# A change to a kernel

A Trainium2 kernel in Tile for eight cores. Each change is traced through the code before it is run; then its result is given, and at the end why.

## The inputs

From the reference program:

~~~python
D_MODEL = 1024
BATCH = 1
SEQ = 1024
DEPTH = 1
RET_HEADS = 4
RET_HD = 64
GDN_HEADS = 4
GDN_HD = 128
HG_HEADS = 4
HG_HD = 64
RET_W = RET_HEADS * RET_HD
GDN_W = GDN_HEADS * GDN_HD
HG_W = HG_HEADS * HG_HD
MIX_W = RET_W + GDN_W + HG_W
CHUNK = 64
CONV_W = 4
ROPE_BASE = 10000.0
N_GROUPS = 4
EXP_PER_GROUP = 8
N_EXPERTS = N_GROUPS * EXP_PER_GROUP
TOP_K = 2
D_EXPERT = 512
MOE_BLOCK = 256
EPS = 1e-6
_SPLITS = (RET_W,) * 4 + (GDN_W,) * 3 + (GDN_HEADS, GDN_HEADS, GDN_W) + (HG_W,) * 4
IN_W = sum(_SPLITS)
_SPLIT_IDX = tuple(int(v) for v in np.cumsum(_SPLITS)[:-1])
kernel_name = 'hybrid_ret_gdn_hgrn2_hmoe'
_drawn_inputs = setup_float32
def setup_float32(seed: int = 0) -> dict:
    key = jax.random.key(0)
    ks = jax.random.split(key, 20)
    f32 = jnp.float32
    def nrm(k, shape, scale):
        return jax.random.normal(k, shape, f32) * scale
    return {
        'x': nrm(ks[0], (BATCH, SEQ, D_MODEL), 1.0),
        'w_in': nrm(ks[1], (DEPTH, D_MODEL, IN_W), D_MODEL ** -0.5),
        'w_out': nrm(ks[2], (DEPTH, MIX_W, D_MODEL), MIX_W ** -0.5),
        'gdn_conv': nrm(ks[3], (DEPTH, CONV_W, 3 * GDN_W), CONV_W ** -0.5),
        'gdn_a_log': jnp.log(jax.random.uniform(ks[4], (DEPTH, GDN_HEADS), f32, 1.0, 16.0)),
        'gdn_dt_bias': nrm(ks[5], (DEPTH, GDN_HEADS), 0.5) - 2.0,
        'ret_norm': 1.0 + nrm(ks[6], (DEPTH, RET_W), 0.02),
        'gdn_norm': 1.0 + nrm(ks[7], (DEPTH, GDN_HD), 0.02),
        'hgrn_norm': 1.0 + nrm(ks[8], (DEPTH, HG_W), 0.02),
        'hgrn_lower_bounds': nrm(ks[9], (DEPTH, HG_W), 0.5),
        'attn_norm': 1.0 + nrm(ks[10], (DEPTH, D_MODEL), 0.02),
        'ffn_norm': 1.0 + nrm(ks[11], (DEPTH, D_MODEL), 0.02),
        'router_group': nrm(ks[12], (DEPTH, D_MODEL, N_GROUPS), D_MODEL ** -0.5),
        'router_expert': nrm(ks[13], (DEPTH, D_MODEL, N_EXPERTS), D_MODEL ** -0.5),
        'w_gate': nrm(ks[14], (DEPTH, N_EXPERTS, D_MODEL, D_EXPERT), D_MODEL ** -0.5),
        'w_up': nrm(ks[15], (DEPTH, N_EXPERTS, D_MODEL, D_EXPERT), D_MODEL ** -0.5),
        'w_down': nrm(ks[16], (DEPTH, N_EXPERTS, D_EXPERT, D_MODEL), D_EXPERT ** -0.5),
        'final_norm': 1.0 + nrm(ks[17], (D_MODEL,), 0.02),
    }
def setup_float32(seed=0):
    import zlib
    import numpy as np
    out = dict(_drawn_inputs(seed))
    spreads = {}
    factors = {'ret_norm': 16.064,
     'gdn_norm': 13.272,
     'hgrn_norm': 18.575,
     'final_norm': 8.275,
     'ffn_norm': 4.179}
    for name, (base, spread) in spreads.items():
        noise = np.random.default_rng([zlib.crc32(name.encode()), seed]).standard_normal(out[name].shape)
        drawn = base * np.exp(spread * noise) if base else spread * noise
        out[name] = jnp.asarray(drawn.astype(out[name].dtype))
    for name, factor in factors.items():
        out[name] = (out[name] * factor).astype(out[name].dtype)
    return out
def setup_inputs():
    return {k: jnp.asarray(v).astype(jnp.bfloat16) for k, v in setup_float32(0).items()}
~~~

## The kernel

This version passes the check below. Parts that the changes do not touch are left out, as marked.

~~~python
import math
import numpy as np
import ml_dtypes
import concourse.bass as bass
from concourse import mybir
from concourse.libnrt import PhysicalAddress, get_dma_mask_from_physical, logical_to_physical_core_id
from concourse.kernels.custom_comms.operand import DstId, remote_transfer
DT = mybir.dt
F32, F32R, BF, I32 = DT.float32, DT.float32r, DT.bfloat16, DT.int32
ACT = mybir.ActivationFunctionType
OP = mybir.AluOpType
AX = mybir.AxisListType
G8 = [list(range(8))]
EPS = 1e-6
NB = 4
CW = 1026
def input_shard_spec():
    ex = (None, ("core_a", "core_b", "hbm"), None, None)
    return {"w_gate": ex, "w_up": ex, "w_down": ex}
def _tables():
    s = np.arange(128)
    t = np.arange(128)
# ... lines 23 to 31 left out
    reset = np.tile((np.arange(512) % 32 != 0).astype(np.float32), (128, 1))
# ... lines 33 to 36 left out
    iota = np.tile(np.arange(128, dtype=np.float32), (128, 1))
    off = {}
    def pack(**parts):
        cols = 0
        for k, v in parts.items():
            off[k] = (cols, v.shape[1])
            cols += v.shape[1]
        return np.concatenate(list(parts.values()), 1)
# ... lines 45 to 47 left out
    for h in range(4):
# ... lines 49 to 54 left out
        gn = np.tile(np.exp(lg * 128 * np.arange(5))[None], (128, 1))
# ... lines 56 to 68 left out
def kernel(tc, ins, outs):
    _body(tc, ins, outs, None)
def _body(tc, ins, outs, probe):
# ... lines 72 to 81 left out
    NC_, NH, NV = const_np.shape[1], heads_np.shape[2], halves_np.shape[2]
    pid = sy.partition_id()
    h = pid & 3
    why = "core index is below 8"
    half = nc.s_assert_within(pid >> 2, 0, 1, skip_runtime_bounds_check_because=why)
    apid = a.partition_id()
    halfa = nc.s_assert_within(apid >> 2, 0, 1, skip_runtime_bounds_check_because=why)
    gpid = g.partition_id()
    hg = gpid & 3
    halfg = nc.s_assert_within(gpid >> 2, 0, 1, skip_runtime_bounds_check_because=why)
    st = ExitStack()
    P = st.enter_context(tc.sbuf_pool(name="main", bufs=1))
    D = st.enter_context(tc.tile_pool(name="dram", bufs=1, space=bass.MemoryType.DRAM))
    a_small = st.enter_context(tc.sbuf_pool(name="small", bufs=1))
    def cs(t, k, n=None):
        o, w = off[k]
        return t[:, o:o + (n or w)]
# ... lines 99 to 101 left out
    wo = P.tile([128, 4, 2, 1024], BF, name="wo")
    A = st.enter_context(tc.sbuf_pool(name="arena", bufs=1))
    M1_ctx = ExitStack()
    M1 = M1_ctx.enter_context(tc.sbuf_pool(name="mix1", bufs=1))
    Mx_ctx = ExitStack()
    M = Mx_ctx.enter_context(tc.sbuf_pool(name="mix", bufs=1))
    TM = Mx_ctx.enter_context(tc.sbuf_pool(name="tmp", bufs=3))
    xs = A.tile([128, 4, 1024], BF, name="xs", offset=32800)
    idb = P.tile([128, 3, 128], BF, name="idb")
    sy.dma_start(out=idb[:], in_=idb_d[:, :].rearrange("p (a b) -> p a b", a=3))
    for tt in range(4):
        e, hh = ((sy, half), (a, halfa))[tt % 2]
        e.dma_start(out=xs[:, tt, :], in_=x[0, bass.ds(hh * 512 + tt * 128, 128), :])
    rowa = a_small.tile([8, 128], BF, name="rowa")
    g.dma_start(out=rowa[:], in_=ins["attn_norm"][0, :].rearrange("(k p) -> k p", p=128))
    rows = a_small.tile([29, 128], BF, name="rows")
    g.memset(rows[:], 0.0)
    xh = a_small.tile([4, 1024], BF, name="xh")
    flag = P.tile([128, 1], F32, name="flag")
    g.dma_start(out=flag[:], in_=flag_d[bass.ds(halfg, 1), :].to_broadcast([128, 1]))
    g.dma_start(out=xh[:], in_=x[0, bass.ds(halfg * 508, 4), :])
    hp = P.tile([128, 2], BF, name="hp")
# ... lines 124 to 129 left out
    rrow = a_small.tile([1, 128], BF, name="rrow")
    g.dma_start(out=rrow[:, 0:64], in_=ins["ret_norm"][:, bass.ds(hg * 64, 64)])
    g.dma_start(out=rrow[:, 64:128], in_=ins["hgrn_norm"][:, bass.ds(hg * 64, 64)])
    W = A.tile([128, 8, CW], BF, name="W", offset=0)
# ... lines 134 to 137 left out
    K = P.tile([128, NC_], F32, name="K")
    sy.dma_start(out=K[:], in_=const_d[:, :])
    Kb = P.tile([128, constb_np.shape[1]], BF, name="Kb")
    sy.dma_start(out=Kb[:], in_=constb_d[:, :])
    KV = P.tile([128, NV], F32, name="KV")
    sy.dma_start(out=KV[0:64, :], in_=halves_d[bass.ds(half * 64, 64), :])
    KH = P.tile([128, NH], F32, name="KH")
    sy.dma_start(out=KH[:], in_=heads_d[bass.ds(h * 128, 128), :])
    wr = P.tile([128, 8, 36], BF, name="wr")
    xo = P.tile([128, 1024], BF, name="xo")
    wod = ins["w_out"]
    Ys = [D.tile([1024 + 512, 512], BF, name=f"Y{i}") for i in range(2)]
    hall = D.tile([8, 128, 1024], BF, name="hall")
    zt = P.tile([128, 1024], BF, name="zt")
    g.memset(zt[:], 0.0)
    def late_loads():
# ... lines 154 to 163 left out
        for e in range(2):
            w3[e] = (A.tile([128, 8, 512], BF, name=f"wg{e}", offset=e * 24576), A.tile([128, 8, 512], BF, name=f"wu{e}", offset=e * 24576 + 8192),
                     A.tile([128, 4, 1024], BF, name=f"wd{e}", offset=e * 24576 + 16384))
            load_expert(e)
    w3 = {}
    def load_expert(e):
        for t, n, k in zip(w3[e], ("w_gate", "w_up", "w_down"), (8, 8, 4)):
            src = ins[n][0, e].rearrange("(k p) f -> p k f", p=128)
            for i in range(4):
                sl = slice(i * k // 4, (i + 1) * k // 4)
                sy.dma_start(out=t[:, sl], in_=src[:, sl])
    ident = P.tile([128, 128], F32, name="identf")
    v.tensor_copy(ident[:], idb[:, 0, :])
    ident = ident[:]
    incl = cs(K, "incl")
    eps = P.tile([128, 4], F32, name="eps")
# ... lines 180 to 184 left out
    onesf = P.tile([128, 128], F32, name="onesf")
    v.memset(onesf[:], 1.0)
    onesr = P.tile([128, 128], F32R, name="onesr")
    v.tensor_copy(onesr[:], onesf[:])
    bones = P.tile([128, 128], F32, name="bones")
# ... lines 190 to 192 left out
    bonesr = P.tile([128, 128], F32R, name="bonesr")
    v.tensor_copy(bonesr[:], bones[:])
    PSctx = ExitStack()
    PS = PSctx.enter_context(tc.psum_pool(name="ps", bufs=3))
    PO = PSctx.enter_context(tc.psum_pool(name="po", bufs=1))
    def ps(shape=(128, 512), dt=F32, tag="g"):
        return PS.tile(list(shape), dt, name="ps" + tag, tag=tag)
    def ph_(shape=(128, 512), dt=F32):
        return ps(shape, dt, "h")
    def big(name, w=512, dt=F32):
        return M.tile([128, w], dt, name=name)
    def tmp(dt=F32, w=512, tag="t", p=128):
        return TM.tile([p, w], dt, name=tag, tag=tag, bufs={"t": 4, "cv": 3, "s2": 1, "u": 4}.get(tag, 2))
    def show(name, ap):
        if probe is not None:
            probe(nc, name, ap)
    sq = a_small.tile([128, 8], F32, name="sq")
    hi = A.tile([128, 8, 512], BF, name="xhi", offset=16416)
    lo = A.tile([128, 8, 512], BF, name="xlo", offset=24608)
    pr = ps((128, 32), BF)
    pe.transpose(pr[:, 0:8], rowa[:], idb[0:8, 0, 0:8])
    gc = P.tile([128, 32], F32, name="gc")
    v.tensor_copy(gc[:, 0:8], pr[:, 0:8])
    junk = A.tile([128, 1024], BF, name="junk", offset=40992)
    junkd = A.tile([128, 1024], BF, name="junkd", offset=43040)
# ... lines 218 to 222 left out
    for k in range(8):
        pt = ps((128, 512), BF, "gh"[k % 2])
        for tt in range(4):
            pe.transpose(pt[:, tt * 128:(tt + 1) * 128], xs[:, tt, k * 128:(k + 1) * 128], idb[:, 0, :])
        a.activation(hi[:, k, :], pt[:], ACT.Copy, scale=gc[:, k:k + 1])
        v.scalar_tensor_tensor(lo[:, k, :], pt[:], gc[:, k:k + 1], hi[:, k, :], op0=OP.mult, op1=OP.subtract)
    prr = ps((128, 32), BF)
    pe.transpose(prr[:, 0:29], rows[:], idb[0:29, 0, 0:29])
    pe.transpose(prr[:, 30:31], rrow[:], idb[0:1, 0, 0:1])
    v.tensor_copy(gc[:, 8:29], prr[:, 8:29])
    v.tensor_copy(gc[:, 30:31], prr[:, 30:31])
    rs = a_small.tile([128, 4], F32, name="rs")
    a.activation(rs[:], sq[:, 0:4], ACT.Ln, scale=1.0 / 1024, bias=eps_c)
    a.activation(rs[:], rs[:], ACT.Exp, scale=-0.5)
    xhf = M1.tile([4, 1024], F32, name="xhf", tag="craw")
    sqh = a_small.tile([4, 2], F32, name="sqh")
# ... lines 239 to 242 left out
    R = M1.tile([128, 512], F32, name="R")
# ... lines 244 to 251 left out
    hhi = a_small.tile([128, 8, 4], BF, name="hhi")
    hlo = a_small.tile([128, 8, 4], BF, name="hlo")
    hft = a_small.tile([128, 8, 4], F32, name="hft")
# ... lines 255 to 258 left out
    raw = M1.tile([128, 3, 516], F32, name="raw")
    def fproj(o, tag):
        p = PO.tile([128, 512], F32, name="pj" + tag, tag=tag) if tag[0] == "o" else ps(tag=tag)
        for k in range(8):
            pe.matmul(p[:], W[:, k, o:o + 128], hi[:, k, :], start=k == 0, stop=False)
            pe.matmul(p[:], W[:, k, o:o + 128], lo[:, k, :], start=False, stop=k == 7)
        return p
    vab = M1.tile([128, 4, 130], F32, name="vab")
    craw = M1.tile([128, 2, 512], F32, name="craw")
    def conv_in(i):
        p = fproj(i * 128, "g")
        v.tensor_tensor(raw[:, i, 3:515], p[:], R[:], op=OP.mult)
        p = ph_((128, 4))
        for k in range(8):
            pe.matmul(p[:], W[:, k, i * 128:(i + 1) * 128], hhi[:, k, :], start=k == 0, stop=False)
            pe.matmul(p[:], W[:, k, i * 128:(i + 1) * 128], hlo[:, k, :], start=False, stop=k == 7)
        v.tensor_copy(raw[:, i, 0:3], p[:, 1:4])
# ... lines 276 to 284 left out
    def silu(dst, src, gain=None, tag="t"):
        e = tmp(tag=tag)
        v.tensor_scalar(e[:], src, -80.0, None, op0=OP.max)
        a.activation(e[:], e[:], ACT.Exp, scale=-1.0)
        a.activation(e[:], e[:], ACT.Ln, bias=one_c)
        a.activation(e[:], e[:], ACT.Exp, scale=-1.0)
        if gain is None:
            v.tensor_tensor(dst, src, e[:], op=OP.mult)
        else:
            v.scalar_tensor_tensor(dst, src, gain, e[:], op0=OP.mult, op1=OP.mult)
    cq = {}
    def conv(i):
        c = tmp(tag="cv")
        a.activation(c[:], raw[:, i, 0:512], ACT.Copy, scale=gc[:, 16 + 4 * i:17 + 4 * i])
        for j in range(1, 4):
            if i < 2:
                v.scalar_tensor_tensor(c[:], raw[:, i, j:j + 512], gc[:, 16 + 4 * i + j:17 + 4 * i + j], c[:], op0=OP.mult, op1=OP.add)
            else:
                w_ = tmp()
                a.activation(w_[:], raw[:, i, j:j + 512], ACT.Copy, scale=gc[:, 16 + 4 * i + j:17 + 4 * i + j])
                g.tensor_tensor(c[:], c[:], w_[:], op=OP.add)
        silu(c[:], c[:])
        cq[i] = c
    kq = M.tile([128, 2, 512], F32, name="kq")
    def l2norm(i, dst):
        s2 = tmp(F32R, tag="s2")
        a.activation(s2[:], cq[i][:], ACT.Square)
        p = ps()
        pe.matmul(p[:], onesr[:], s2[:], start=True, stop=True)
        rr = tmp()
        a.activation(rr[:], p[:], ACT.Ln, bias=eps_c)
        if i == 0:
            a.activation(rr[:], rr[:], ACT.Exp, scale=-0.5, bias=lnq_c)
        else:
            a.activation(rr[:], rr[:], ACT.Exp, scale=-0.5)
        v.tensor_tensor(kq[:, dst, :], cq[i][:], rr[:], op=OP.mult)
# ... lines 321 to 324 left out
    sp = a_small.tile([128, 10, 4], F32, name="sp")
    spz, spa, spl = sp[:, 0:2, :], sp[:, 2:4, :], sp[:, 4:6, :]
    v.tensor_scalar(sp[:, 0, :], vab[:, :, 128], hp[:, 1:2], None, op0=OP.add)
    v.tensor_scalar(sp[:, 1, :], vab[:, :, 129], -1.0, None, op0=OP.mult)
    v.scalar_tensor_tensor(spa, spz, -1.0, spz, op0=OP.mult, op1=OP.max)
    a.activation(spl, spa, ACT.Exp, scale=-1.0)
    a.activation(spl, spl, ACT.Ln, bias=one_c)
    v.scalar_tensor_tensor(spa, spz, 0.0, spl, op0=OP.max, op1=OP.add)
    nea = a_small.tile([128, 1], F32, name="nea")
    a.activation(nea[:], hp[:, 0:1], ACT.Exp)
# ... lines 335 to 341 left out
    Gc = a_small.tile([128, 8], F32, name="Gc")
    v.tensor_copy(Gc[:], pg[:])
    ekd = a_small.tile([128, 4], F32, name="ekd")
    v.tensor_tensor(ekd[:], Gc[:, 4:8], Gc[:, 0:4], op=OP.subtract)
    a.activation(ekd[:], ekd[:], ACT.Exp)
    eGl = a_small.tile([128, 8], F32, name="eGl")
    a.activation(eGl[:], Gc[:], ACT.Exp)
    beg = a_small.tile([128, 4], F32, name="beg")
# ... lines 350 to 364 left out
    def m4(ap):
        return ap.unsqueeze(1).to_broadcast([128, 4, 128])
    def r4(ap):
        return ap.rearrange("p (a b) -> p a b", a=4)
    BG = tmp()
    v.tensor_tensor(BG[:], Df[:], pB[:], op=OP.mult)
    show("kq", kq[:].rearrange("p a b -> p (a b)"))
    AT = big("AT")
    kdq = M.tile([128, 4, 2, 128], F32, name="kdq")
# ... lines 374 to 384 left out
    rhs2 = M.tile([128, 4, 2, 128], F32, name="rhs2")
# ... lines 386 to 390 left out
    def c4(ap):
        return ap.unsqueeze(2).to_broadcast([128, 4, 128])
# ... lines 393 to 398 left out
    identr = P.tile([128, 128], F32R, name="identr")
    v.tensor_copy(identr[:], ident)
    TTf = M.tile([128, 512], F32, name="TTf")
    Ts = []
    def m2(ap):
        return ap.unsqueeze(1).to_broadcast([128, 2, 128])
    def r2(ap):
        return ap.rearrange("p (a b) -> p a b", a=2)
    def th(tag):
        return TM.tile([128, 256], F32R, name=tag, tag=tag, bufs=2)
    for hh in range(2):
        LT, T, TT = th(f"LT{hh}"), th(f"T{hh}"), th(f"TT{hh}")
# ... lines 411 to 419 left out
    for li in range(1, 7):
        for hh in range(2):
            T, TT = Ts[hh]
            LT = th(f"LT{hh}")
# ... lines 424 to 429 left out
            X = th(f"X{hh}")
# ... lines 431 to 445 left out
    TT = TTf
    uw = M.tile([128, 4, 2, 128], F32, name="uw", tag="kq")
# ... lines 448 to 455 left out
    PT = M.tile([128, 512], F32, name="PT", tag="GamT")
    QtT = M.tile([128, 512], F32, name="QtT", tag="AT")
# ... lines 458 to 469 left out
    SP = [None]
    fin = M.tile([128, 192], F32, name="fin")
    for n in range(4):
# ... lines 473 to 485 left out
        else:
            s_ = M.tile([128, 256], F32, name=f"SP{n}")
# ... lines 488 to 493 left out
    rot = M1.tile([64, 2, 512], F32, name="rot", tag="zraw")
    sy.dma_start(out=rot[0:32], in_=craw[32:64])
    a.dma_start(out=rot[32:64], in_=craw[0:32])
    qk = M.tile([128, 2, 512], F32, name="qkr")
    t1 = tmp(tag="u")
    for i in range(2):
        g.tensor_tensor(qk[0:64, i, :], craw[0:64, i, :], KV[0:64, 0:512], op=OP.mult)
        g.tensor_tensor(t1[0:64, :], rot[:, i, :], KV[0:64, 512:1024], op=OP.mult)
        g.tensor_tensor(qk[0:64, i, :], qk[0:64, i, :], t1[0:64, :], op=OP.add)
    B = slice(64, 128)
    t2, t3, t4 = tmp(tag="u"), big("gcum"), tmp(tag="u")
# ... lines 505 to 508 left out
    v.scalar_tensor_tensor(t4[B, :], hfv, 0.0, t2[B, :], op0=OP.min, op1=OP.subtract)
    v.tensor_scalar(t4[B, :], t4[B, :], -10.0, None, op0=OP.max)
    v.tensor_tensor_scan(t3[B, :], cs(Kb, "reset")[B, :], t4[B, :], 0.0, op0=OP.mult, op1=OP.add)
    v.scalar_tensor_tensor(t2[B, :], hfv, 0.0, t2[B, :], op0=OP.max, op1=OP.add)
    kg = qk[B, 1, :]
    a.activation(kg, t2[B, :], ACT.Exp, scale=-1.0)
    e = tmp(tag="u")
    v.tensor_scalar(e[B, :], craw[B, 0, :], -80.0, None, op0=OP.max)
    a.activation(e[B, :], e[B, :], ACT.Exp, scale=-1.0)
    a.activation(e[B, :], e[B, :], ACT.Ln, bias=one_c[B])
# ... lines 519 to 523 left out
    E = tmp(tag="u")
# ... lines 525 to 534 left out
    for lv in range(2):
        qab = M.tile([128, 2, 512], F32, name="qab")
# ... lines 537 to 545 left out
        for tt in range(4):
            sl = slice(tt * 128, tt * 128 + 128)
            pe.matmul(p[:, sl], qab[B, 1, sl], qab[B, 0, sl], start=True, stop=True)
        v.copy_predicated(r4(att[:]), m4(cs(K, ("m0", "m1")[lv])).bitcast(I32), r4(p[:]))
    gl = a_small.tile([128, 16], F32, name="gl")
    v.tensor_copy(gl[B, :], g32[:, :, 31])
# ... lines 552 to 557 left out
    egl = a_small.tile([128, 16], F32, name="egl")
    a.activation(egl[B, :], gl[B, :], ACT.Exp)
    cumg = a_small.tile([128, 17], F32, name="cumg")
    v.memset(cumg[B, 0:1], 0.0)
    v.tensor_tensor_scan(cumg[B, 1:17], onesf[B, 0:16], gl[B, :], 0.0, op0=OP.mult, op1=OP.add)
    Fm = a_small.tile([128, 16], F32, name="Fm")
    a.activation(Fm[B, :], cumg[B, 0:16], ACT.Exp)
# ... lines 565 to 573 left out
    bv = M.tile([128, 4, 320], F32, name="bv")
# ... lines 575 to 577 left out
    pc = ph_()
    for tt in range(4):
        sl = slice(tt * 128, tt * 128 + 128)
        pe.matmul(pc[:, sl], qk[0:64, 1, sl], qk[0:64, 0, sl], start=True, stop=True)
    sc = big("sc")
    v.tensor_tensor(r4(sc[:]), r4(pc[:]), m4(KH[:, 0:128]), op=OP.mult)
    S = M.tile([128, 16, 64], F32, name="S")
    v.memset(S[B, 0, :], 0.0)
    v.memset(S[0:64, 0, :], 0.0)
    for tt in range(4):
        p = ph_((128, 320))
        pe.matmul(p[:], kt[:, tt * 128:(tt + 1) * 128], bv[:, tt, :], start=True, stop=True)
        dst = S[0:64, tt + 1, :] if tt < 3 else fin[0:64, 128:192]
        v.scalar_tensor_tensor(dst, S[0:64, tt, :], KH[0:64, 769:770], p[0:64, 0:64], op0=OP.mult, op1=OP.add)
        for u in range(4):
            n = tt * 4 + u
            dst = S[B, n + 1, :] if n < 15 else fin[B, 128:192]
            v.scalar_tensor_tensor(dst, S[B, n, :], egl[B, n:n + 1], p[B, 64 + u * 64:128 + u * 64], op0=OP.mult, op1=OP.add)
    show("fin", fin[:])
    rec = M1.tile([128, 8, 192], F32, name="rec", tag="raw")
    with tc.collective(replica_groups=G8, shared_outs=[rec[:]], sems=1) as cc:
        (r_,) = cc.sems
        inc = cc.remote_dma_broadcast_einops(rec[:], fin[:], remote_sem=r_, repeat="R p f -> S p R f")
        cc.wait_inc(r_, inc, acquire=[rec[:]])
    zraw = M1.tile([128, 2, 512], F32, name="zraw", tag="zraw")
    for i in range(2):
        p = fproj(640 + 128 * i, ("oT", "oR")[i])
        v.tensor_tensor(zraw[:, i, :], p[:], R[:], op=OP.mult)
    late_loads()
    gz, gr = zraw[:, 0, :], zraw[:, 1, :]
    silu(gz, gz, gc[:, 28:29], tag="u")
    silu(gr, gr, gc[:, 30:31], tag="u")
    oT = PO.tile([128, 512], F32, name="oT", tag="oT")
    pe.matmul(oT[:], zt[:, 0:128], zt[:, 0:512], start=True, stop=False)
    pW = ps()
    Wx = M.tile([128, 512], F32, name="Wx", tag="eGrow")
    for n in range(4):
        sl = slice(n * 128, n * 128 + 128)
        pe.matmul(oT[:, sl], uw[:, n, 0, :], kdq[:, n, 1, :], start=False, stop=False)
        if n:
            pe.matmul(oT[:, sl], SP[n][:, 0:128], QtT[:, sl], start=False, stop=False)
            pe.matmul(pW[:, sl], SP[n][:, 128:256], QtT[:, sl], start=True, stop=True)
    a.activation(Wx[:, 0:128], QtT[:, 0:128], ACT.Copy)
    a.activation(Wx[:, 128:512], pW[:, 128:512], ACT.Copy)
    oR = PO.tile([128, 512], F32, name="oR", tag="oR")
    pe.matmul(oR[:], zt[:, 0:128], zt[:, 0:512], start=True, stop=False)
    for tt in range(4):
        sl = slice(tt * 128, tt * 128 + 128)
        pe.matmul(oR[0:64, sl], vab[:, tt, 0:64], sc[:, sl], start=False, stop=False)
        pe.matmul(oR[0:64, sl], S[0:64, tt, :], qe[0:64, sl], start=False, stop=False)
        pe.matmul(oR[B, sl], vab[:, tt, 64:128], att[:, sl], start=False, stop=False)
        for u in range(4):
            n = tt * 4 + u
            cl = slice(n * 32, n * 32 + 32)
            pe.matmul(oR[B, cl], S[B, n, :], qe[B, cl], start=False, stop=False)
    vp = v.partition_id()
    Sin = M.tile([128, 192], F32, name="Sin")
    v.tensor_scalar(Sin[:], rec[:, bass.ds(vp & 3, 1), :].rearrange("p a b -> p (a b)"), flag[:], None, op0=OP.mult)
    bd = M.tile([128, 128], F32, name="bd")
    g.memset(bd[:], 0.0)
    v.tensor_copy(bd[0:64, 0:64], Sin[0:64, 128:192])
    v.tensor_copy(bd[B, 64:128], Sin[B, 128:192])
    pe.matmul(oT[:], Sin[:, 0:128], Wx[:], start=False, stop=True)
    pe.matmul(oR[:], bd[:], qx[:], start=False, stop=True)
    snd = M1.tile([128, 8, 2, 2, 64], BF, name="snd", tag="craw")
    for i, (o, gate, on, hd) in enumerate(((oT, gz, onesr, 128), (oR, gr, bonesr, 64))):
        s2 = tmp(F32R, tag="s2")
        a.activation(s2[:], o[:], ACT.Square)
        p = ps()
        pe.matmul(p[:], on[:], s2[:], start=True, stop=True)
        rr = tmp()
        a.activation(rr[:], p[:], ACT.Ln, scale=1.0 / hd, bias=eps_c)
        a.activation(rr[:], rr[:], ACT.Exp, scale=-0.5)
        m = tmp()
        v.tensor_tensor(m[:], o[:], gate, op=OP.mult)
        v.tensor_tensor(m[:], m[:], rr[:], op=OP.mult)
        show("mixed%d" % i, m[:])
        mv = m[:].rearrange("p (s t) -> p s t", s=8)
        a.activation(snd[:, :, i, 0, :], mv, ACT.Copy)
        v.tensor_tensor(snd[:, :, i, 1, :], mv, snd[:, :, i, 0, :], op=OP.subtract)
    A2 = a_small
    rcv = A2.tile([128, 8, 2, 2, 64], BF, name="rcv")
    with tc.collective(replica_groups=G8, shared_outs=[rcv[:]], sems=1) as cc:
        (r_,) = cc.sems
        inc = cc.remote_dma_broadcast_einops(rcv[:].rearrange("p r a b t -> p r (a b t)"), snd[:].rearrange("p r a b t -> p r (a b t)"), remote_sem=r_, rearrange="R p S f -> S p R f")
        cc.wait_inc(r_, inc, acquire=[rcv[:]])
    Mx_ctx.close()
    M1_ctx.close()
    N_ctx = ExitStack()
    N = N_ctx.enter_context(tc.sbuf_pool(name="moe", bufs=1, reuse_waits="tile"))
    N2 = N_ctx.enter_context(tc.sbuf_pool(name="moe2", bufs=2, reuse_waits="tile"))
    for e in (2, 3):
        w3[e] = (N.tile([128, 8, 512], BF, name=f"wg{e}"), N.tile([128, 8, 512], BF, name=f"wu{e}"), N.tile([128, 4, 1024], BF, name=f"wd{e}"))
    ffb = N.tile([128, 1024], BF, name="ffb")
    sy.dma_start(out=ffb[:], in_=ins["ffn_norm"][:, :].to_broadcast([128, 1024]))
    load_expert(2)
    load_expert(3)
    fnb = N.tile([128, 1024], BF, name="fnb")
    sy.dma_start(out=fnb[:], in_=ins["final_norm"][:].unsqueeze(0).to_broadcast([128, 1024]))
    gwr = N.tile([128, 8, 36], F32, name="gwr")
    v.tensor_tensor(gwr[:], wr[:], gc[:, 8:16].unsqueeze(2).to_broadcast([128, 8, 36]), op=OP.mult)
    h1 = N.tile([128, 1024], F32, name="h1")
    hr = N.tile([128, 1024], BF, name="hr")
    h1T = N.tile([128, 8, 128], F32, name="h1T")
    sm = N.tile([128, 64], F32, name="sm")
    junk3 = N.tile([128, 1024], BF, name="junk3")
    Wd = N.tile([128, 40], F32, name="Wd")
    v.memset(Wd[:], 0.0)
    Wall = N.tile([128, 8, 40], F32, name="Wall")
    mx = N.tile([128, 4, 2, 2, 128], BF, name="mx")
    for hf_ in range(2):
        (v.tensor_copy if hf_ else a.copy)(mx[:, :, :, :, hf_ * 64:hf_ * 64 + 64].rearrange("p h a b t -> p (h a b) t"),
                                           rcv[:, hf_ * 4:hf_ * 4 + 4].rearrange("p h a b t -> p (h a b) t"))
    with tc.collective(replica_groups=G8, shared_outs=[Wall[:], hall[:]], sems=3) as cc:
        sems = list(cc.sems)
        incs = []
        for nh in range(2):
            p = ps()
            ns = slice(nh * 512, nh * 512 + 512)
            for c in range(16):
                hh, i, q = c // 4, (c // 2) % 2, c % 2
                pe.matmul(p[:], mx[:, hh, i, q, :], wo[:, hh, i, ns], start=c == 0, stop=c == 15)
            v.tensor_tensor(h1[:, ns], p[:], xo[:, ns], op=OP.add)
            v.tensor_tensor(hr[:, ns], h1[:, ns], ffb[:, ns], op=OP.mult)
            incs.append(cc.remote_dma_broadcast_einops(hall[:, :, ns], hr[:, ns], remote_sem=sems[nh], repeat="R p f -> S R p f"))
            a.activation(junk3[:, ns], h1[:, ns], ACT.Square, accum_out=sm[:, nh:nh + 1])
            p = ph_()
            for k in range(4):
                pe.transpose(p[:, k * 128:(k + 1) * 128], h1[:, (nh * 4 + k) * 128:(nh * 4 + k + 1) * 128], ident)
            a.activation(h1T[:, nh * 4:nh * 4 + 4, :].rearrange("p a b -> p (a b)"), p[:], ACT.Copy)
        show("h1", h1[:])
        pl = ps((128, 36))
        for k in range(8):
            pe.matmul(pl[:], h1T[:, k, :], gwr[:, k, :], start=k == 0, stop=k == 7)
        v.tensor_tensor(sm[:, 2:3], sm[:, 0:1], sm[:, 1:2], op=OP.add)
        rs2 = Wd[:, 32:33]
        a.activation(sm[:, 2:3], sm[:, 2:3], ACT.Ln, scale=1.0 / 1024, bias=eps_c)
        a.activation(rs2, sm[:, 2:3], ACT.Exp, scale=-0.5)
        lg = N.tile([128, 36], F32, name="lg")
        v.tensor_scalar(lg[:], pl[:], rs2, None, op0=OP.mult)
        show("lg", lg[:])
        gmx = sm[:, 3:4]
        v.tensor_reduce(gmx, lg[:, 0:4], axis=AX.X, op=OP.max)
        goh = sm[:, 4:8]
        v.tensor_scalar(goh, lg[:, 0:4], gmx, None, op0=OP.is_equal)
        gsc = sm[:, 40:44]
        v.tensor_tensor_scan(gsc, onesf[:, 0:4], goh, 0.0, op0=OP.mult, op1=OP.add)
        v.scalar_tensor_tensor(goh, gsc, 1.0, goh, op0=OP.is_equal, op1=OP.mult)
        ge = sm[:, 8:12]
        v.tensor_scalar(ge, lg[:, 0:4], gmx, None, op0=OP.subtract)
        gs = sm[:, 12:13]
        a.activation(ge, ge, ACT.Exp, accum_out=gs)
        msk = N.tile([128, 32], F32, name="msk")
        m48 = msk[:].rearrange("p (a b) -> p a b", b=8)
        v.tensor_scalar(sm[:, 36:40], goh, 1e30, -1e30, op0=OP.mult, op1=OP.add)
        v.tensor_tensor(m48, lg[:, 4:36].rearrange("p (a b) -> p a b", b=8), goh.unsqueeze(2).to_broadcast([128, 4, 8]), op=OP.mult)
        v.tensor_tensor(m48, m48, sm[:, 36:40].unsqueeze(2).to_broadcast([128, 4, 8]), op=OP.add)
        m8 = sm[:, 16:24]
        v.max(m8, msk[:])
        d21 = sm[:, 24:25]
        v.tensor_tensor(d21, sm[:, 17:18], sm[:, 16:17], op=OP.subtract)
        lastexp = a.activation(d21, d21, ACT.Exp)
        v.scalar_tensor_tensor(sm[:, 25:26], d21, 1.0, gs, op0=OP.add, op1=OP.mult)
        p12 = sm[:, 28:30]
        v.reciprocal(p12[:, 0:1], sm[:, 25:26])
        v.tensor_tensor(p12[:, 1:2], p12[:, 0:1], d21, op=OP.mult)
        Wt = N.tile([128, 2, 32], F32, name="Wt")
        for i in range(2):
            v.tensor_scalar(Wt[:, i, :], msk[:], sm[:, 16 + i:17 + i], p12[:, i:i + 1], op0=OP.is_equal, op1=OP.mult)
        v.tensor_tensor(Wd[:, 0:32], Wt[:, 0, :], Wt[:, 1, :], op=OP.add)
        show("Wd", Wd[:])
        incs.append(cc.remote_dma_broadcast_einops(Wall[:], Wd[:], remote_sem=sems[2], repeat="R p f -> S p R f"))
        for nh in range(2):
            cc.wait_inc(sems[nh], incs[nh], acquire=[hall[:, :, nh * 512:nh * 512 + 512]])
        cc.wait_inc(sems[2], incs[2], acquire=[Wall[:]])
    PSctx.close()
    def act_set_after(name, inst):
        pl_ = a.preload_act_table_set(name)
        tc.add_manual_dep(pl_.ins, inst.ins.name, mybir.DependencyInfo(mybir.DependencyClass.NoSync, mybir.DependencyReason.DATA), reason="table set order")
    act_set_after("silu_and_others", lastexp)
    P2ctx = ExitStack()
    Q = P2ctx.enter_context(tc.psum_pool(name="q", bufs=8))
    def q8(shape, dt=F32):
        return Q.tile(list(shape), dt, name="q", tag="q")
    def fl(ap):
        return ap.rearrange("p a b -> p (a b)")
    W4 = N.tile([128, 8, 4], F32, name="W4")
    v.tensor_copy(W4[:], Wall[:, :, bass.ds(vp * 4, 4)])
    mk = N.tile([128, 8, 4], BF, name="mk")
    v.tensor_scalar(mk[:], W4[:], 0.0, None, op0=OP.is_gt)
    pp = q8((128, 8, 4))
    pe.matmul(fl(pp[:]), idb[:, 2, :], fl(mk[:]), start=True, stop=False)
    for i in range(7):
        pe.matmul(pp[:, i + 1:8, :], idb[:, 1, :], mk[:, i:i + 1, :].to_broadcast([128, 7 - i, 4]), start=False, stop=i == 6)
    pos = N.tile([128, 8, 4], F32, name="pos")
    pen = N.tile([128, 8, 4], F32, name="pen")
    v.tensor_scalar(pen[:], mk[:], -1e6, 1e6, op0=OP.mult, op1=OP.add)
    v.tensor_tensor(pos[:], pp[:], pen[:], op=OP.add)
    posb = N.tile([128, 8, 4], BF, name="posb")
    v.tensor_copy(posb[:], pos[:])
    info = N.tile([128, 8, 4, 7], BF, name="info")
    g.iota(info[:, :, :, 0], [[128, 8], [0, 4]], base=0, channel_multiplier=0, allow_small_or_imprecise_dtypes=True)
    g.iota(info[:, :, :, 1], [[0, 8], [0, 4]], base=0, channel_multiplier=1, allow_small_or_imprecise_dtypes=True)
    g.memset(info[:, :, :, 6], 1.0)
    rsw = Wall[:, :, 32:33].to_broadcast([128, 8, 4])
    g.tensor_copy(info[:, :, :, 2], W4[:])
    g.tensor_tensor(info[:, :, :, 3], W4[:], info[:, :, :, 2], op=OP.subtract)
    g.tensor_copy(info[:, :, :, 4], rsw)
    g.tensor_tensor(info[:, :, :, 5], rsw, info[:, :, :, 4], op=OP.subtract)
    trash = N.tile([128, 4], F32, name="trash")
    g.iota(trash[:], [[128, 4]], base=1024, channel_multiplier=1, allow_small_or_imprecise_dtypes=True)
    iob = N.tile([128, 128], BF, name="iob")
    g.iota(iob[:], [[1, 128]], base=0, channel_multiplier=0, allow_small_or_imprecise_dtypes=True)
    hrows = hall[:].rearrange("r p f -> (r p) f")
    def dispatch(e):
        oh = N2.tile([128, 8, 128], BF, name="oh", tag="oh")
        v.tensor_tensor(oh[:], iob[:].unsqueeze(1).to_broadcast([128, 8, 128]), posb[:, :, e:e + 1].to_broadcast([128, 8, 128]), op=OP.is_equal)
        pi = q8((128, 7))
        for j in range(8):
            pe.matmul(pi[:], oh[:, j, :], info[:, j, e, :], start=j == 0, stop=j == 7)
        ix = N2.tile([128, 12], F32, name="ix", tag="ix", bufs=4)
        ii = N2.tile([128, 2], I32, name="ii", tag="ii", bufs=4)
        v.tensor_copy(ix[:, 0:7], pi[:])
        v.tensor_tensor(ii[:, 0:1], ix[:, 0:1], ix[:, 1:2], op=OP.add)
        xe = N2.tile([128, 1024], BF, name="xe", tag="xe", bufs=4)
        g.indirect_dma_start(out=xe[:], out_offset=None, in_=hrows, in_offset=bass.IndirectOffsetOnAxis(ap=ii[:, 0:1], axis=0))
        v.tensor_tensor(ix[:, 7:9], ix[:, 2:6:2], ix[:, 3:6:2], op=OP.add)
        v.tensor_scalar(ix[:, 9:10], ix[:, 6:7], -1.0, 1.0, op0=OP.mult, op1=OP.add)
        v.tensor_tensor(ix[:, 10:11], ix[:, 0:1], ix[:, 1:2], op=OP.add)
        v.scalar_tensor_tensor(ii[:, 1:2], ix[:, 9:10], trash[:, e:e + 1], ix[:, 10:11], op0=OP.mult, op1=OP.add)
        return ix, ii, xe
    def gathered(d):
        ix, ii, xe = d
        xs_ = N2.tile([128, 1024], BF, name="xs_", tag="xs_")
        a.activation(xs_[:, 0:512], xe[:, 0:512], ACT.Copy, scale=ix[:, 8:9])
        v.tensor_scalar(xs_[:, 512:1024], xe[:, 512:1024], ix[:, 8:9], None, op0=OP.mult)
        xT = N2.tile([128, 8, 128], BF, name="xT", tag="xT", bufs=4)
        pt = q8((128, 8, 128), BF)
        for k in range(8):
            pe.transpose(pt[:, k, :], xs_[:, k * 128:(k + 1) * 128], idb[:, 0, :])
        a.activation(xT[:, 0:4], pt[:, 0:4], ACT.Copy)
        v.tensor_copy(xT[:, 4:8], pt[:, 4:8])
        return xT
    def gate_up(e, xT):
        wge, wue, wde = w3[e]
        pgt_, pup = q8((128, 4, 128)), q8((128, 4, 128))
        for w_, p in ((wge, pgt_), (wue, pup)):
            for f in range(4):
                for k in range(8):
                    pe.matmul(p[:, f, :], w_[:, k, f * 128:(f + 1) * 128], xT[:, k, :], start=k == 0, stop=k == 7)
        sg = N2.tile([128, 4, 128], BF, name="sg", tag="sg")
        hT = N2.tile([128, 4, 128], BF, name="hT", tag="hT")
        i_ = a.activation(sg[:], pgt_[:], ACT.Silu)
        v.tensor_tensor(hT[:], sg[:], pup[:], op=OP.mult)
        return hT, i_
    def down(e, hT, d):
        ix, ii, xe = d
        ye = N2.tile([128, 2, 512], BF, name="ye", tag="ye")
        for nh in range(2):
            pd = q8((128, 512))
            for f in range(4):
                pe.matmul(pd[:], hT[:, f, :], w3[e][2][:, f, nh * 512:(nh + 1) * 512], start=f == 0, stop=f == 3)
            if nh:
                a.activation(ye[:, nh, :], pd[:], ACT.Copy, scale=ix[:, 7:8])
            else:
                v.tensor_scalar(ye[:, nh, :], pd[:], ix[:, 7:8], None, op0=OP.mult)
            g.indirect_dma_start(out=Ys[nh][:], out_offset=bass.IndirectOffsetOnAxis(ap=ii[:, 1:2], axis=0), in_=ye[:, nh, :], in_offset=None, compute_op=OP.add)
    ds_ = [dispatch(e) for e in range(4)]
    xts = [gathered(d) for d in ds_]
    hts = {}
    for e in range(5):
        if e < 4:
            hts[e], silu_i = gate_up(e, xts[e])
        if e:
            down(e - 1, hts[e - 1], ds_[e - 1])
    act_set_after("natural_log_exp_and_others", silu_i)
    ry = A.tile([128, 8, 1024], BF, name="ry", offset=24576)
    fo = A.tile([128, 8, 1024], BF, name="fo", offset=0)
    rys = [ry[:, 0:4, :].rearrange("p a (b c) -> p (a b) c", c=512), ry[:, 4:8, :].rearrange("p a (b c) -> p (a b) c", c=512)]
    with tc.collective(replica_groups=G8, shared_outs=[ry[:]], sems=2) as cc:
        sems = list(cc.sems)
        incs = [cc.remote_dma_broadcast_einops(rys[nh], Ys[nh][0:1024, :].rearrange("(s p) f -> s p f", p=128), remote_sem=sems[nh], rearrange="R S p f -> S p R f") for nh in range(2)]
        v.memset(fo[:], 0.0)
        for nh in range(2):
            cc.wait_inc(sems[nh], incs[nh], acquire=[rys[nh]])
        for nh in range(2):
            p = q8((128, 512))
            ns = slice(nh * 512, nh * 512 + 512)
            for r in range(8):
                pe.matmul(p[:], idb[:, 0, :], rys[nh][:, r, :], start=r == 0, stop=r == 7)
            v.tensor_tensor(h1[:, ns], h1[:, ns], p[:], op=OP.add)
            a.activation(junk3[:, ns], h1[:, ns], ACT.Square, accum_out=sm[:, 30 + nh:31 + nh])
    show("h2", h1[:])
    rs3 = sm[:, 32:33]
    v.tensor_tensor(rs3, sm[:, 30:31], sm[:, 31:32], op=OP.add)
    a.activation(rs3, rs3, ACT.Ln, scale=1.0 / 1024, bias=eps_c)
    a.activation(rs3, rs3, ACT.Exp, scale=-0.5)
    ob = N.tile([128, 1024], BF, name="ob")
    v.scalar_tensor_tensor(ob[:], h1[:], rs3, fnb[:], op0=OP.mult, op1=OP.mult)
    with tc.collective(replica_groups=G8, shared_outs=[fo[:]], sems=1) as cc:
        (r_,) = cc.sems
        for arm in tc.SwitchCoreId([mybir.EngineType.Pool], n=512):
            rank = arm.logical % 8
            ph0 = logical_to_physical_core_id(arm.logical - rank, arm.node_id_4, trn_type="TRN2")
            free = get_dma_mask_from_physical(arm.pa.phys, ph0)
            mask = sum(1 << q for q in [q for q in range(16) if free >> q & 1][:8])
            pa = PhysicalAddress.from_phys(ph0)
            cc.remote_dma_fused([remote_transfer(dst_ids=[DstId(rid=pa.rid, pnc=pa.pnc)], dma_engine_mask=mask, remote_sem=r_.sem, src=ob[:], dst=fo[:, rank, :])])
            if rank == 0:
                cc.wait_inc(r_, 64, acquire=[fo[:]])
    out = outs[0]
    for hf_ in range(2):
        (sy, a)[hf_].dma_start(out=out[0, hf_ * 512:(hf_ + 1) * 512, :].rearrange("(r p) f -> p r f", p=64), in_=fo[hf_ * 64:hf_ * 64 + 64])
    P2ctx.close()
    N_ctx.close()
    st.close()
~~~

## The check

Each version is built for the chip and then run in the instruction-level simulator with its race detector on. The run must end, and the outputs must be finite and agree with the reference within bounds. A version can fail by a data race, a semaphore race, a deadlock, NaN or inf, wrong values, a read of memory that it has not written, or a refusal by the build. The simulator fills memory that was never written with NaN and refuses most reads of bytes that still belong to an earlier tile. Tile gives a tile its slot at its first write; tiles of one tag take their slots in the order in which the code first writes them, while other ready work may be reordered; a deadlock over slots is found when the kernel is built. The race detector takes semaphore waits and drains, with what follows from them, as order. Queue order serves between TensorE's matmuls and transposes, except in the row-tile case below; on another engine it does not order a compute instruction's write after an earlier compute instruction's read, whatever the distance. It also counts as data races, when nothing orders them, two engines on one PSUM bank and 32-partition quadrant, reads included; two matmuls from different row tiles of one tiling mode into one bank and quadrant; and two Pool instructions in which different Q7 cores both read or both write the same 16 partitions, the cores being counted from each operand's start partition. A wait on an engine's compute instruction covers its earlier compute instructions. Most reads of SBUF or PSUM bytes last written under another tensor's name are refused, padding included.

## Change 1, to the kernel above

~~~diff
--- before.py
+++ after.py
@@ -775,6 +775,13 @@
     v.tensor_tensor(pos[:], pp[:], pen[:], op=OP.add)
     posb = N.tile([128, 8, 4], BF, name="posb")
     v.tensor_copy(posb[:], pos[:])
+    pcn = q8((128, 4))
+    for i in range(8):
+        pe.matmul(pcn[:], idb[:, 1, :], mk[:, i, :], start=i == 0, stop=i == 7)
+    nrf = N.tile([128, 2], F32, name="nrf")
+    v.tensor_reduce(nrf[:, 0:1], pcn[:], axis=AX.X, op=OP.max)
+    nri = N.tile([128, 1], I32, name="nri")
+    v.tensor_scalar(nri[:], nrf[:, 0:1], 127.0, None, op0=OP.add)
     info = N.tile([128, 8, 4, 7], BF, name="info")
     g.iota(info[:, :, :, 0], [[128, 8], [0, 4]], base=0, channel_multiplier=0, allow_small_or_imprecise_dtypes=True)
     g.iota(info[:, :, :, 1], [[0, 8], [0, 4]], base=0, channel_multiplier=1, allow_small_or_imprecise_dtypes=True)
@@ -843,6 +850,14 @@
                 v.tensor_scalar(ye[:, nh, :], pd[:], ix[:, 7:8], None, op0=OP.mult)
             g.indirect_dma_start(out=Ys[nh][:], out_offset=bass.IndirectOffsetOnAxis(ap=ii[:, 1:2], axis=0), in_=ye[:, nh, :], in_offset=None, compute_op=OP.add)
     ds_ = [dispatch(e) for e in range(4)]
+    cnt = nc.values_load(nri[0:1, 0:1], min_val=127, max_val=1151, skip_runtime_bounds_check_because="an expert has at most 1024 tokens")
+    with tc.If(cnt > 255):
+        with tc.For_i(1, cnt >> 7):
+            v.tensor_scalar(pos[:], pos[:], -128.0, None, op0=OP.add)
+            v.tensor_copy(posb[:], pos[:])
+            for e in range(4):
+                d = dispatch(e)
+                down(e, gate_up(e, gathered(d))[0], d)
     xts = [gathered(d) for d in ds_]
     hts = {}
     for e in range(5):
~~~

### Trace

1. The diff by hunk.
 - Hunk 1, after `posb`: a new PSUM tile `pcn` (tag "q", `q8((128, 4))`), eight accumulating matmuls into it, `nrf` (F32, [128,2]) filled by `v.tensor_reduce`, and `nri` (I32, [128,1]) filled by `v.tensor_scalar`.
 - Hunk 2, after `ds_`: `nc.values_load` of `nri[0:1, 0:1]` into `cnt`, a `tc.If(cnt > 255)` and a `tc.For_i(1, cnt >> 7)`. The body rewrites `pos` and `posb`, then for four experts runs `dispatch`, `gathered`, `gate_up` and `down`. It adds tiles under the tags oh, ix, ii, xe, xs_, xT, sg, hT, ye and q. No semaphore is written by hand.

2. The count itself. `pe.matmul(pcn[:], idb[:, 1, :], mk[:, i, :], start=i == 0, stop=i == 7)` contracts over 128 partitions and accumulates over i = 0..7. The contents of `idb` lie in the lines left out at the head of `_body`. The passing code multiplies `idb[:, 1, :]` with `mk` of earlier source blocks to form prefix positions, which is the role of a ones matrix. Under that reading each row of `pcn` holds the four expert counts. Shapes: stationary [128,128], moving [128,4], output [128,4] F32. Both operands are bf16 and were written earlier, `mk` by VectorE and `idb` by DMA. The accumulation into one bank starts with `start=True`; two live tiles never share a bank, so no other group's bits are cleared.

3. Is the reduction legal? `v.tensor_reduce(nrf[:, 0:1], pcn[:], axis=AX.X, op=OP.max)` has one PSUM input and an SBUF output along the free axis, which VectorE does. `nrf[:, 1:2]` is never written and never read. `nri` then gets count + 127 as I32, small and exact. The register read takes `nri[0:1, 0:1]`, whose writer is that `tensor_scalar` under the same name. The range 127 to 1151 matches a count of 0 to 1024. This part holds.

4. Condition and trips. A count of 100 gives 227, so the If is skipped. A count of 129 gives 256: the If is entered, `256 >> 7` is 2, and `For_i(1, 2)` runs once. A count of 300 gives 427, and `427 >> 7` is 3, hence trips 1 and 2. Subtracting 128 from `pos` per trip moves tokens 128..255 into the one-hot window 0..127; earlier ones become negative and match nothing in `iob`, and the 1e6 penalty stays large. Rows not matched get `ix[:, 6] = 0` and go to the trash rows. The arithmetic of the extra rounds is coherent. bf16 rounding of `posb` beyond 256 concerns values outside the window: positions of 256 or more cannot round below 128. Whether the branch is taken on this data does not decide the build, which must schedule the body anyway.

5. PSUM slots, tag "q", `bufs=8`. Before the If: `pp`, `pcn` and four `pi` tiles, each released once VectorE has read it. That is six, all with readers ahead of the If. In the body each expert takes `pi`, `pt`, `pgt_`, `pup` and two `pd`, and these are also consumed in order. Taken alone, this tag closes through its readers.

6. SBUF slots of `dispatch`. The declarations are `tag="ix", bufs=4`, `tag="ii", bufs=4` and `tag="xe", bufs=4`. The line `ds_ = [dispatch(e) for e in range(4)]` writes four of each first: ix 0..3 in slots 0..3, likewise ii and xe. When may slot 0 be released? The last readers of ix 0 are in `gathered(ds_[0])` (`scale=ix[:, 8:9]`) and `down(0, hts[0], ds_[0])` (`scale=ix[:, 7:8]`). Those of ii 0 include the scatter in `down`, which reads `ii[:, 1:2]`. The reader of xe 0 is `gathered`. All of these stand after the new block: `xts = [gathered(d) for d in ds_]` and the loop `for e in range(5)`.

7. The fifth tile. Inside the loop, e = 0 calls `dispatch(0)`, whose `v.tensor_copy(ix[:, 0:7], pi[:])` is the first write of ix number 4. All four slots are held, so it needs ix 0 released, that is, `down(0, …)` after the If finished. ii 4 needs the same, and xe 4 needs `gathered(ds_[0])`. The body reaches none of those readers: it calls `gathered(d)` and `down(e, …, d)` with its own `d`, never with an element of `ds_`.

8. Could the scheduler bring the later readers forward, ahead of the If? The candidates are `gathered(ds_[0])`, `gate_up(0, xts[0])` and `down(0, …)`. The first of them writes an `xs_` tile (`tag="xs_"`, default `bufs=2`) and an `xT` tile (`bufs=4`). Tiles of one tag are first written in code order, and the body's `xs_` and `xT` come earlier in the code than those of `xts`. Thus the outer `xs_` must follow the body's first `xs_`. The body's `xs_` reads its own `xe` and `ix`, which wait for the slots of ds_[0], whose release waits for the outer `gathered` and `down`. The ring is: body ix 4 → release of ix 0 → outer `down(0)` → outer `xT`/`xs_` → body `xs_` → body ix 4. The tags `hT`, `sg`, `ye` and q tie the outer work behind the body in the same way.

9. Does the If open a way out? Its contents are scheduled as one unit that cannot be interleaved with outside instructions, so no outer `down(0)` can run in the middle of the body after part of it has been issued. A data-dependent skip does not help: the slots for the body's tiles are assigned when the kernel is built, whether or not the count ever exceeds 128.

10. Remaining places, briefly. `pos` and `posb` are rewritten in place after the earlier `dispatch` reads, both on VectorE, with Tile making the waits. The scatters into `Ys` accumulate in DRAM, and Tile tracks those accesses too. The experts `w3[e]` are read only. `nrf` and `nri` add about 12 bytes per partition before padding. The two outer `dispatch` lines for `oh` (`bufs=2`) are released by their own matmuls. None of these produces an earlier certain fault. Operand rules for `values_load` are not in the Trainium skill, which does not say; nothing printed refuses it.

11. Weighing. The circular wait over ix, ii and xe is certain on every schedule, because four tiles of each tag stay live across a block that asks for a fifth, and the slot order blocks every reordering. It would be met while the schedule is formed, before any value or race can be seen. A refusal for another builder rule is possible but has no printed support. The forecast is a deadlock over slots found at the build.

Verdict before the run: it deadlocks (chance of passing: 4 in 100).

### Result

The version deadlocked.

~~~text
concourse.bass_interp.DeadlockException: Deadlock detected!
Tile fo_2469 (needed by I-2474, InstMemset from kernel.py::875) is waiting for a slot of tag 'offset=0 bytes=16384 bufs=1 align_bytes=32' of pool 'arena' (bufs=1); live tiles on the bytes of that tag's free slots: wg0_1091, wu0_1092.
Tile ry_2468 (needed by I-2470, InstRemoteDMABroadcastHostgenTriggerAnt from kernel.py::872) is waiting for a slot of tag 'offset=24576 bytes=16384 bufs=1 align_bytes=32' of pool 'arena' (bufs=1); live tiles on the bytes of that tag's free slots: wg1_1106, wu1_1107.
Tile ix_1554 (needed by I-1518, BassTileConditionalBlock from kernel.py::854) is waiting for a slot of tag 'ix' (without tag= or offset=, a tile's tag is its name) of pool 'moe2' (bufs=4); all of that tag's slots are held by ix_1430, ix_1453, ix_1476, ix_1499.
If the tiles on a line above must be live at the same time, raise bufs= for their tag or give some of them another tag.
If tiles on the same bytes must be live at the same time, give one of them other bytes, for example with offset= or a larger ring window.
Core 0, ins I-2052, InstActivation from kernel.py::819 deadlocked waiting for instruction I-1948, InstActivation from kernel.py::819 to start in instruction I-2052
Core 0, ins I-2053, InstTensorScalarPtr from kernel.py::820 deadlocked waiting for instruction I-1948, InstActivation from kernel.py::819 to start in instruction I-2053
Core 0, ins I-2056, InstMatmult from kernel.py::824 deadlocked waiting for instruction I-2052, InstActivation from kernel.py::819 to complete in instruction I-2056
Core 0, ins I-2056, InstMatmult from kernel.py::824 deadlocked waiting for instruction I-2043, InstMatmult from kernel.py::846 to start in instruction I-2056
Core 0, ins I-2057, InstMatmult from kernel.py::824 deadlocked waiting for instruction I-2052, InstActivation from kernel.py::819 to complete in instruction I-2057
[cut]
~~~

## Trying a fix

Steps 6 to 9 found it: the conditional block I-1518 needs ix_1554 while ix_1430, ix_1453, ix_1476 and ix_1499 wait for outer readers behind it. The fo_2469 and ry_2468 lines follow, since wg0_1091 and wg1_1106 also keep unreached readers. The block belongs after those readers.

~~~diff
--- before.py
+++ after.py
@@ -851,4 +851,11 @@
             g.indirect_dma_start(out=Ys[nh][:], out_offset=bass.IndirectOffsetOnAxis(ap=ii[:, 1:2], axis=0), in_=ye[:, nh, :], in_offset=None, compute_op=OP.add)
     ds_ = [dispatch(e) for e in range(4)]
+    xts = [gathered(d) for d in ds_]
+    hts = {}
+    for e in range(5):
+        if e < 4:
+            hts[e], silu_i = gate_up(e, xts[e])
+        if e:
+            down(e - 1, hts[e - 1], ds_[e - 1])
     cnt = nc.values_load(nri[0:1, 0:1], min_val=127, max_val=1151, skip_runtime_bounds_check_because="an expert has at most 1024 tokens")
     with tc.If(cnt > 255):
@@ -859,11 +866,4 @@
                 d = dispatch(e)
                 down(e, gate_up(e, gathered(d))[0], d)
-    xts = [gathered(d) for d in ds_]
-    hts = {}
-    for e in range(5):
-        if e < 4:
-            hts[e], silu_i = gate_up(e, xts[e])
-        if e:
-            down(e - 1, hts[e - 1], ds_[e - 1])
     act_set_after("natural_log_exp_and_others", silu_i)
     ry = A.tile([128, 8, 1024], BF, name="ry", offset=24576)
~~~

All readers of the first four ix, ii and xe tiles now precede the block, so its fifth tiles find free slots, and no SBUF is added. ry and fo wait for the block's last weight reads, which no longer wait for later work. The risks left are the table preload, tied only to the outer Silu, and a builder rule for the nested loop that the deadlock hid. Passing is more likely than not. Chance of passing: 72 in 100.

The patched version passed the check.

The pass confirms that the build can order the block once the outer `gathered` and `down` calls precede it; the patched version was not run on a chip. The patch cures the fault and keeps the whole change. It does not show that the branch ran. One place is left to mind: `act_set_after("natural_log_exp_and_others", silu_i)` still names the outer Silu, not the block's.

## Why change 1 failed

An If is placed as one unit, and tiles of one tag are first written in code order; the notes on Tile carry the first, "The check" the second. So a tile asked for inside the block cannot wait for a reader that must itself follow the block.

Before the change each of the tags ix, ii and xe was asked for four times in all, with `bufs=4`. No fifth tile existed, so no slot had to be released for another.

On a chip. The build stops while the instructions are being ordered, so no program exists and nothing reaches a chip.

The trace in hindsight. The forecast of a deadlock was right. Steps 6 to 9 decided it.

Step 8 also holds for tag q. The `pi` tiles of `ds_` come before the block, but in the failing version every q tile of the outer `gathered`, `gate_up` and `down` came after the block's in the code. The message fits this: I-2056, a transpose into `pt` (line 824), waits for I-2043, a matmul into `pd` (line 846), to start.

Step 10 speaks of "two outer `dispatch` lines for `oh`"; there is one such line, and four outer calls run it.

Step 2 rests on the left-out contents of `idb`, which do not bear on the deadlock. The patched version settles the open doubt in step 10 on `values_load`: the build takes it. Whether the branch runs on these inputs is not shown.

To carry over. When a helper that allocates tagged tiles is called again inside an If placed between the first calls and their last readers, count the tiles of each tag still live there against `bufs`, and check whether later readers can run before the block.
